# A change to a kernel

A Trainium2 kernel in Tile. Each change is traced through the code before it is run; then its result is given, and at the end why.

## The inputs

From the reference program:

~~~python
D_MODEL = 1024
BATCH = 1
SEQ = 256
DEPTH = 2
MIX_W = D_MODEL // 4
N_BRANCH = 4
CHUNK = 64
EPS = 1e-6
ROPE_BASE = 10000.0
CONV_K = 4
RET_HEADS = 4
RET_DK = MIX_W // RET_HEADS
RET_DV = MIX_W // RET_HEADS
SSD_HEADS = 4
SSD_P = MIX_W // SSD_HEADS
SSD_N = 128
SSD_GROUPS = 2
SSD_CONV_CH = MIX_W + 2 * SSD_GROUPS * SSD_N
GLA_HEADS = 4
GLA_DK = MIX_W // (2 * GLA_HEADS)
GLA_DV = MIX_W // GLA_HEADS
GLA_RANK = 16
GLA_TAU = 16.0
ML_HEADS = 4
ML_DK = MIX_W // ML_HEADS
ML_DV = MIX_W // ML_HEADS
D_FF = 2816
N_EXPERTS = 8
TOP_K = 2
EXPERT_FF = 2816
IN_SIZES = (
    MIX_W, MIX_W, MIX_W, MIX_W,
    MIX_W, SSD_CONV_CH, SSD_HEADS,
    GLA_HEADS * GLA_DK, GLA_HEADS * GLA_DK, MIX_W, MIX_W, GLA_RANK,
    2 * MIX_W, MIX_W, MIX_W, ML_HEADS, ML_HEADS,
    N_BRANCH * D_MODEL,
)
IN_COLS = sum(IN_SIZES)
Q_BLOCK = 128
NEG_INF = -1e30
MLA_HEADS = 8
QK_NOPE = 64
QK_ROPE = 32
V_HEAD = 64
Q_LORA = 256
KV_LORA = 128
ROPE_THETA = 10000.0
POOL_GROUPS = 4
def setup_inputs(seed=0):
    out = dict(first_inputs(seed))
    for name, value in second_inputs(seed + 1).items():
        if name != "x":
            out[name + "_2"] = value
    return out
def setup_inputs(seed=0):
    import zlib
    import numpy as np
    out = dict(_drawn_inputs(seed))
    spreads = {}
    factors = {'ret_norm_g': 4.864,
     'gla_norm_g': 2.789,
     'ml_conv_b': 3.07,
     'ml_b_i': 64.0,
     'ml_norm_g': 8.0,
     'g_cq_2': 5.71,
     'g_ckv_2': 3.471}
    for name, (base, spread) in spreads.items():
        noise = np.random.default_rng([zlib.crc32(name.encode()), seed]).standard_normal(out[name].shape)
        drawn = base * np.exp(spread * noise) if base else spread * noise
        out[name] = jnp.asarray(drawn.astype(out[name].dtype))
    for name, factor in factors.items():
        out[name] = (out[name] * factor).astype(out[name].dtype)
    return out
~~~

## The kernel

This version passes the check below. Parts that the changes do not touch are left out, as marked.

~~~python
# ... lines 1 to 4 stand in the diff
from concourse import mybir
F32 = mybir.dt.float32
F32R = mybir.dt.float32r
I32 = mybir.dt.int32
AF = mybir.ActivationFunctionType
ALU = mybir.AluOpType
AX = mybir.AxisListType
PSUM = bass.MemoryType.PSUM
D = 1024
S = 256
KD = D // 128
# ... lines 16 to 19 left out
KH = 2
K2 = KH // 2
# ... lines 22 to 100 left out
class Net:
    def __init__(self, ctx, tc, A, offs, stop=None):
        self.tc, self.nc, self.A, self.offs, self.stop = tc, tc.nc, A, offs, stop
        nc = tc.nc
        self.const = ctx.enter_context(tc.tile_pool(name="const", bufs=1))
        self.wp = ctx.enter_context(tc.tile_pool(name="wp", bufs=1))
        self.act = ctx.enter_context(tc.tile_pool(name="act", bufs=1))
        self.ps = ctx.enter_context(tc.tile_pool(name="ps", bufs=4, space=PSUM))
        lead = self.const.tile([128, A["lead"].shape[1]], F32, name="lead")
# ... lines 110 to 116 stand in the diff
                for c in range(2):
                    self.sq_half(self.x[t][:, c * 512:(c + 1) * 512], self.xss[t], c)
        nc.sync.dma_start(self.cb, A["cbase"])
        self.C = {}
        for n in CBASE:
            o, w = offs["cbase"][n]
            self.C[n] = self.cb[:, o:o + w]
        self.L = {n: lead[:, o:o + w] for n, (o, w) in offs["lead"].items()}
        self.ident = self.L["ident"]
        self.cone = self.const.tile([128, 1], F32, name="cone1")
        nc.vector.memset(self.cone, 1.0)
    def mm(self, name="mm"):
# ... lines 129 to 151 stand in the diff
        mm(out, a[1], b[0], start=False, stop=False)
        mm(out, a[0], b[1], start=False, stop=stop)
    def split(self, hi, lo, src, scale=None):
        nc = self.nc
        if scale is None:
            nc.scalar.copy(hi, src)
            nc.vector.tensor_tensor(lo, src, hi.bitcast(F32), ALU.subtract)
        else:
            nc.scalar.activation(hi, src, AF.Copy, scale=scale)
            nc.vector.scalar_tensor_tensor(lo, src, scale, hi.bitcast(F32), ALU.mult, ALU.subtract)
    def rstd(self, ss, inv_n, pool, tag, mul=1.0):
        nc = self.nc
        n = ss.shape[-1]
        v, y, u, z = [pool.tile([128, n], F32, tag="rs" + tag + a, name="rs" + a, bufs=2) for a in "vyuz"]
# ... lines 166 to 174 left out
                nc.vector.tensor_scalar(z, y, -mul / 8192.0, None, ALU.mult)
                y = z
            nc.vector.scalar_tensor_tensor(y, u, -c, y, ALU.add, ALU.mult)
# ... lines 178 to 184 stand in the diff
        self.nc.scalar.activation(junk[:, :src.shape[-1]], src, AF.Square, accum_out=ss)
    def sq_half(self, src, ss, c, scale=1.0):
        junk = self.act.tile([128, 512], F32, tag="junk", name="junk", bufs=2)
        self.nc.scalar.activation(junk, src, AF.Square, scale=scale, accum_out=ss[:, c:c + 1])
    def new_ss(self):
        return [self.act.tile([128, 2], F32, tag=f"xss{t}", name="xss", bufs=2) for t in range(2)]
    def rstd_of(self, ss):
        s = self.act.tile([128, 1], F32, tag="nss", name="nss", bufs=2)
        self.tt(s, ss[:, 0:1], ss[:, 1:2], ALU.add)
        return self.rstd(s, 1.0 / D, self.act, "n")
    def norm_begin(self, g):
        self.ng = g
        self.nhT = [self.act.tile([128, KD, S], F32R, tag=f"hT{i}", name=f"hT{i}") for i in range(2)]
    def norm_tile(self, t):
        nc, hT, g = self.nc, self.nhT, self.ng
        ts = slice(t * 128, (t + 1) * 128)
        for q in range(0, KD, 4):
            p = self.sm("pT")
            for k in range(4):
                nc.tensor.transpose(p[:, k * 128:(k + 1) * 128], self.x[t][:, (q + k) * 128:(q + k + 1) * 128],
                                    self.ident)
# ... lines 206 to 216 stand in the diff
                self.tt(s[:, t:t + 1], self.xss[t][:, 0:1], self.xss[t][:, 1:2], ALU.add)
# ... lines 218 to 229 stand in the diff
        self.nc.scalar.activation(out, p, AF.Copy, scale=self.r[t])
    def keep_f(self, out, p):
        n = p.shape[-1] // S
        rb = self.rb[:p.shape[0]]
        if n == 1:
            self.tt(out, p, rb, ALU.mult)
        else:
            self.tt(out.rearrange("p (a s) -> p a s", a=n), p.rearrange("p (a s) -> p a s", a=n),
                    rb.unsqueeze(1).to_broadcast([p.shape[0], n, S]), ALU.mult)
    def to_T(self, hT, h, t, n, scale=None):
# ... lines 240 to 248 left out
    def tok(self, hT, k, t):
        return (hT[0][:, k, t * 128:(t + 1) * 128], hT[1][:, k, t * 128:(t + 1) * 128])
    def gemm(self, hT, src, parts, by_tile=False):
        nc = self.nc
        nK = src.shape[0] // 128
        outs = []
        for p in parts:
            if p[0] == "t":
                outs.append([self.mm(), self.mm()])
            else:
                outs.append(None)
        nf = sum(p[0] == "f" for p in parts)
        fb = self.fb = [self.mm() for _ in range((nf + 1) // 2)]
        j = 0
        for i, p in enumerate(parts):
            if p[0] == "f":
                outs[i] = fb[j // 2][:, (j % 2) * S:(j % 2 + 1) * S]
                j += 1
        if by_tile:
# ... lines 268 to 287 stand in the diff
                if p[0] == "t":
# ... lines 289 to 302 stand in the diff
    def view(t, shape):
        n = int(np.prod(shape[1:]))
        v = t[:shape[0], :n]
        if len(shape) == 3:
            return v.rearrange("p (a b) -> p a b", a=shape[1])
        if len(shape) == 4:
            return v.rearrange("p (a b c) -> p a b c", a=shape[1], b=shape[2])
        return v
# ... lines 311 to 320 left out
        self.nc.scalar.activation(out, src, AF.Tanh, scale=0.5)
        self.nc.vector.scalar_tensor_tensor(out, out, 1.0, src, ALU.add, ALU.mult)
    def log_sig_parts(self, z, tag, scale=1.0):
# ... lines 324 to 328 left out
        nc.scalar.activation(e, e, AF.Exp, scale=-1.0)
# ... lines 330 to 335 left out
        nc.scalar.activation(acc, src, AF.Identity, bias=b, scale=w[:, taps - 1:taps])
# ... lines 337 to 341 left out
    def head_out(self, o, gate, g, tag, add=0.0):
        nc = self.nc
        sq = self.slot([128, 8, 64], "hsq")
        ss = self.T([128, 8], "hss", bufs=2)
# ... lines 346 to 348 left out
        nc.vector.tensor_reduce(ss, sq, AX.X, ALU.add)
        r = self.rstd(ss, 1.0 / 64, self.mx, "h", 0.5)
        self.tt(y, o8, r.unsqueeze(2).to_broadcast([128, 8, 64]), ALU.mult)
# ... lines 352 to 360 stand in the diff
                for t in range(2):
                    nc.tensor.transpose(p[:, k * S + t * 128:k * S + t * 128 + 128],
                                        y[:, t, (q + k) * 128:(q + k + 1) * 128], self.ident)
            if g is None:
                pv = p.rearrange("p (k s) -> p k s", k=2)
                self.split(hl[0][:, q:q + 2, :], hl[1][:, q:q + 2, :], pv)
            else:
                for k in range(2):
                    self.split(hl[0][:, q + k, :], hl[1][:, q + k, :], p[:, k * S:(k + 1) * S],
                               g[:, q + k:q + k + 1])
        return hl
# ... lines 372 to 374 left out
        for n, src in (("q", qk[0]), ("k", qk[1])):
# ... lines 376 to 433 left out
    def ssd(self, szp, xb, bcp, dt):
        nc, K, C = self.nc, self.K, self.C
# ... lines 436 to 439 left out
        for i, src in enumerate(xb + bcp):
# ... lines 441 to 473 left out
        for blk in range(3):
            p = self.sm()
            if blk == 1:
                nc.tensor.matmul(p, C["L"], dta[:, 0].unsqueeze(2).to_broadcast([128, 4, 128]), start=True, stop=False)
                nc.tensor.matmul(p, C["ones"], R[1], start=False, stop=True)
            else:
                nc.tensor.matmul(p, C["L"], R[blk // 2], start=True, stop=True)
            G = self.slot([128, 2, 2, 128], "sG")
            nc.scalar.activation(G.rearrange("p a b c -> p (a b c)"), p, AF.Exp)
            c0 = blk * 128
# ... lines 484 to 505 left out
    def gla(self, qp, kp, vg, gap):
        nc, K, C = self.nc, self.K, self.C
# ... lines 508 to 519 left out
        m0, _, ln = self.log_sig_parts(p[:, :S], "gl", 1.0 / 16)
# ... lines 521 to 526 left out
            nc.tensor.matmul(e2v[:, t, 1], la[:, t], C["L"] if t == 0 else C["U"], start=True, stop=True)
# ... lines 528 to 557 left out
        dg = pdg[:, :128].rearrange("p (t a h) -> p t a h", t=2, a=16)
# ... lines 559 to 569 left out
        A = []
# ... lines 571 to 598 left out
    def mlstm(self, qkp, vo, lf, ip):
        nc, K, C = self.nc, self.K, self.C
# ... lines 601 to 603 left out
        for i, src in enumerate(qkp):
# ... lines 605 to 612 left out
                nc.gpsimd.tensor_scalar(R[t][:, h], C["L"], lf[:, t, h:h + 1], None, ALU.mult)
# ... lines 614 to 617 left out
        nc.tensor.matmul(pc[:, 4:8], C["ones"], lf[:, 0], start=True, stop=False)
        nc.tensor.matmul(pc[:, 4:8], C["U"], lf[:, 1], start=False, stop=True)
        m = self.T([128, 2, 4], "mm_")
        mx = self.T([128, 3, 4], "mmx")
# ... lines 622 to 628 left out
                nc.tensor.matmul(p, C["ones"], R[0], start=True, stop=False)
# ... lines 630 to 669 left out
        for blk in range(3):
# ... lines 671 to 673 left out
            st = self.slot([128, 4, 128], "mst")
# ... lines 675 to 677 left out
        for h in range(4):
            hs = slice(64 * h, 64 * h + 64)
            nc.tensor.matmul(o[:, hs], sT[0][:, h], v[0][:, hs], start=True, stop=True)
        for h in range(4):
            hs = slice(64 * h, 64 * h + 64)
            os_ = slice(256 + 64 * h, 256 + 64 * h + 64)
            nc.tensor.matmul(o[:, os_], sT[1][:, h], v[0][:, hs], start=True, stop=False)
            nc.tensor.matmul(o[:, os_], sT[2][:, h], v[1][:, hs], start=False, stop=True)
        hh = self.slot([128, 8, 64], "mh")
        self.tt(hh, o.rearrange("p (a d) -> p a d", d=64),
# ... lines 688 to 711 stand in the diff
                    nc.vector.scalar_tensor_tensor(mt, g, 1.0, p, ALU.add, ALU.mult)
                else:
                    nc.vector.scalar_tensor_tensor(g, g, 1.0, p, ALU.add, ALU.mult)
                    (nc.vector if last else nc.gpsimd).tensor_tensor(mt, mt, g, ALU.add)
    def accumulate(self, ps, lhs, w, done, nxt=None, late=False, head=0):
        nt = len(ps)
# ... lines 718 to 727 stand in the diff
        for t in range(nt):
            for k in range(head):
                one(k, t, ws[k])
        for k in range(head, tail):
            wt = row(k)
            for t in range(nt):
                one(k, t, wt)
        if nt == 1:
            for c in range(2):
                done(0, c, ps[0][c])
            return
        ws = [row(k) for k in range(tail, nK)]
        if nxt is not None:
            self.norm_begin(nxt)
        def last(t, c):
            for k in range(tail, nK):
                one(k, t, ws[k - tail], (c,))
        with self.tc.manual_schedule(engines={mybir.EngineType.PE}):
# ... lines 746 to 764 stand in the diff
            xs = self.x[t][:, c * 512:(c + 1) * 512]
            if r is None:
# ... lines 767 to 771 left out
    def merged_out(self, merged, w, done, nxt, late):
        nc = self.nc
        mT = {}
        for t in range(2):
            for q in range(2):
                p = self.sm("pT")
                for k in range(4):
                    kk = q * 4 + k
# ... lines 780 to 782 left out
                self.split(mT[t, q][0], mT[t, q][1], p, 0.5)
        ps = [[self.mm() for c in range(2)] for t in range(2)]
        def lhs(k, t):
            ks = slice(k % 4 * 128, k % 4 * 128 + 128)
            return mT[t, k // 4][0][:, ks], mT[t, k // 4][1][:, ks]
        self.accumulate(ps, lhs, w, done, nxt, late, HEAD)
    def mix1(self, l, nxt):
        nc, A = self.nc, self.A
        self.layer = l
        hT = self.hT
# ... lines 793 to 807 stand in the diff
            self.keep_t(gvgs[t], gvg[t], t)
        o = self.gemm(hT, W[:, 2048:2332], [("f", blk(0)), ("f", blk(28)), ("f", blk(156))])
# ... lines 810 to 812 left out
        for t in range(2):
            nc.tensor.transpose(p[:, t * 28:t * 28 + 28], ga[:, t * 128:t * 128 + 128], self.ident[:28, :28])
        s12 = self.T([128, 2, 28], "s12")
        nc.scalar.copy(s12, p[:, :56].rearrange("p (t c) -> p t c", t=2))
        gq = self.T([128, S], "gq")
        gk = self.T([128, S], "gk")
        nc.vector.scalar_tensor_tensor(gq, o[1], 32.0 ** -0.5, self.rb, ALU.mult, ALU.mult)
        self.keep_f(gk, o[2])
        dt, lf, ip = self.small_logs([s12[:, t, 16:20] for t in range(2)], [s12[:, t, 20:28] for t in range(2)])
        y[2] = self.gla(gq, gk, gvgs, ga)
        self.gemm(hT, W[:, 2844:3356], [("f", blk(c)) for c in (0, 128, 256, 384)])
        mq = [self.eslot([128, 2, S], "mqr") for _ in range(2)]
        for i in range(2):
            self.keep_f(mq[i].rearrange("p a s -> p (a s)"), self.fb[i])
        ovo = self.gemm(hT, W[:, 3356:3868], [("t", 0, 512)])[0]
        vo = [self.eslot([128, 512], "mvo") for _ in range(2)]
# ... lines 829 to 835 stand in the diff
            self.keep_t(sz[:, t], o[0][t][:, :S], t)
        xr = [self.eslot([128, 2, S], "sxr") for _ in range(3)]
        self.keep_f(xr[0].rearrange("p a s -> p (a s)"), self.fb[0])
        self.gemm(hT, W[:, 1536:2048], [("f", blk(c)) for c in (0, 128, 256, 384)])
        for i in range(2):
# ... lines 841 to 847 stand in the diff
            self.keep_f(qk[i], self.fb[i])
        rvg = self.gemm(hT, W[:, 512:1024], [("t", 0, 512)])[0]
        vg = [self.eslot([128, 512], "rvg") for _ in range(2)]
# ... lines 851 to 858 stand in the diff
        hT = self.hT
        rb2 = self.rb.unsqueeze(1).to_broadcast([128, 2, S])
        G = [self.T([128, FF // 128, S], f"G{i}", F32R) for i in range(2)]
        ws = [self.wload([w[k0 * 128:(k0 + KH) * 128, :256] for w in (w1, w3)]) for k0 in range(0, KD, KH)]
        ps = [self.mm() for t in range(2)]
# ... lines 864 to 871 stand in the diff
            for b in range(2):
                nc.tensor.transpose(pT[:, b * S + t * 128:b * S + t * 128 + 128], a[:, b * 128:b * 128 + 128],
                                    self.ident)
        self.split(G[0][:, 0:2, :], G[1][:, 0:2, :], pT.rearrange("p (b s) -> p b s", b=2))
        for c0 in range(256, FF, 512):
# ... lines 877 to 888 stand in the diff
                f = c0 // 128 + 2 * b
                self.tt(a, ps[0][b].rearrange("p (b s) -> p b s", b=2), rb2, ALU.mult)
                nc.scalar.activation(a, a, AF.Silu)
                self.tt(a, ps[1][b].rearrange("p (b s) -> p b s", b=2), a, ALU.mult)
                self.split(G[0][:, f:f + 2, :], G[1][:, f:f + 2, :], a)
        py = [[self.mm() for c in range(2)] for t in range(2)]
        self.accumulate(py, lambda k, t: self.tok(G, k, t), w2, done_of(self.r), nxt, late)
    def mmf(self, o, wh, wl, hT, k, start, stop):
        mm = self.nc.tensor.matmul
        xh, xl = hT[0][:, k, :], hT[1][:, k, :]
        mm(o, wh, xh, start=start, stop=False, skip_group_check=True)
        mm(o, wl, xh, start=False, stop=False, skip_group_check=True)
        mm(o, wh, xl, start=False, stop=stop, skip_group_check=True)
    def ffn1(self, l, nxt):
        A = self.A
        self.ffn(A["ffn_w1"][0], A["ffn_w3"][0], A["ffn_w2"][0], self.adder, nxt, False)
    def swiglu(self, hT, w1, w3, w2, done):
        nc = self.nc
        G = [self.T([128, FF // 128, 128], f"G{i}", F32R, bufs=2) for i in range(2)]
        for c0 in range(0, FF, 512):
            n = min(512, FF - c0)
# ... lines 910 to 919 stand in the diff
            self.tt(a[:, :n], ps[1][:, :n], a[:, :n], ALU.mult)
            m = n // 128
            p = self.sm("pT")
            for k in range(m):
                nc.tensor.transpose(p[:, k * 128:(k + 1) * 128], a[:, k * 128:(k + 1) * 128], self.ident)
            f0 = c0 // 128
            self.split(G[0][:, f0:f0 + m, :], G[1][:, f0:f0 + m, :], p[:, :n].rearrange("p (k i) -> p k i", k=m))
        py = [[self.mm() for c in range(2)]]
        self.accumulate(py, lambda k, t: (G[0][:, k, :], G[1][:, k, :]), w2, done)
    def route(self, hT):
        nc, C = self.nc, self.C
# ... lines 931 to 946 left out
        lo = lg.unsqueeze(2).to_broadcast(shp)
# ... lines 948 to 956 left out
        mx = self.T([128, 2], "lmx")
# ... lines 958 to 967 left out
        nc.tensor.matmul(p[:, 8:16], C["ones"], sel[:, 0], start=True, stop=False)
        nc.tensor.matmul(p[:, 8:16], C["U"], sel[:, 1], start=False, stop=True)
        nc.tensor.matmul(p[:, 16:24], C["ones"], sel[:, 0], start=True, stop=False)
        nc.tensor.matmul(p[:, 16:24], C["ones"], sel[:, 1], start=False, stop=True)
# ... lines 972 to 978 left out
    def expert(self, e, base, hs, sel, gate, pos):
        nc, A = self.nc, self.A
        P = self.T([128, 2, 128], "oh", F32R, bufs=2)
        ps = pos
        if base:
            ps = self.T([128, 2, 8], "posb", bufs=2)
# ... lines 985 to 994 left out
        for c in range(2):
            p = self.sm()
            cs = slice(c * 512, (c + 1) * 512)
# ... lines 998 to 1014 left out
    def moe(self, l):
        nc, tc = self.nc, self.tc
        sel, gate, pos, ci = self.route(self.hT)
        g = self.gain(self.A["ffn_norm_g"][l])
        h = []
        for t in range(2):
            f = self.act.tile([128, D], F32, tag="h", name="h", bufs=2)
            h.append([self.T([128, D], f"hs{i}", F32R, bufs=2) for i in range(2)])
            nc.vector.scalar_tensor_tensor(f, self.x[t], self.r[t], g, ALU.mult, ALU.mult)
            self.split(h[t][0], h[t][1], f)
        for e in range(NE):
            self.expert(e, 0, h, sel, gate, pos)
        if OVERFLOW:
            with tc.If(nc.values_load(ci[0:1, 0:1], min_val=0, max_val=S) > CAP):
                for e in range(NE):
                    self.expert(e, 128, h, sel, gate, pos)
# ... lines 1031 to 1040 stand in the diff
            self.sumsq(cin[t][:, 256:384], ss[:, 2 + t:3 + t], ckv[:, t])
        nc.vector.tensor_scalar(ss[:, 2:4], ss[:, 2:4], 2.0, None, ALU.mult)
        r = self.rstd(ss, 1.0 / 256, self.mx, "c")
        for t in range(2):
# ... lines 1045 to 1051 stand in the diff
            nc.tensor.transpose(p[:, t * 128:t * 128 + 128], ckv[:, t], self.ident)
        self.split(ckT[0], ckT[1], p[:, :S], gk[:, 0:1])
        cos = K["mcos"].rearrange("p (t d) -> p t d", t=2)
        sin = K["msin"].rearrange("p (t d) -> p t d", t=2)
        def rope(dst, src, t, n):
# ... lines 1057 to 1059 left out
            w = self.T([128, 4, 4, 16], "rp", bufs=2)
            self.tt(w[:, 0, :n], src[:, :, 0:16], c, ALU.mult)
            self.tt(w[:, 1, :n], src[:, :, 16:32], s, ALU.mult)
            self.tt(w[:, 2, :n], src[:, :, 16:32], c, ALU.mult)
# ... lines 1064 to 1085 stand in the diff
                rope(q[:, :, 64:], q[:, :, 64:], t, 4)
                nc.gpsimd.tensor_copy(kk[:, :, 64:], kr.to_broadcast([128, 4, 32]))
                for dst, src in ((qT, q), (kT, kk)):
# ... lines 1089 to 1095 stand in the diff
        sums = self.T([128, 2, 8], "ssum")
        pT = {}
        for t in range(2):
            nj = 128 * (t + 1)
            per = 512 // nj
            for h0 in range(0, 8, per):
                p = self.sm()
                pv = p.rearrange("p (h j) -> p h j", h=per)
                for h in range(per):
                    for jt in range(t + 1):
                        hd = h0 + h
                        nc.tensor.matmul(pv[:, h, jt * 128:jt * 128 + 128], qT[t, hd // 4][:, hd % 4],
                                         kT[jt, hd // 4][:, hd % 4], start=True, stop=jt < t)
                    nc.tensor.matmul(pv[:, h, nj - 128:], self.mrow[:, 0:128], self.mrow[:, 128:256],
# ... lines 1110 to 1116 stand in the diff
                                         scale=scale, accum_out=sums[:, t, hd:hd + 1])
# ... lines 1118 to 1131 stand in the diff
                    nc.tensor.matmul(o[:, h * 64:h * 64 + 64], pT[t, h, jt], v[jt][:, h], start=jt == 0, stop=jt == t)
            self.tt(y, o.rearrange("p (h d) -> p h d", h=8), sums[:, t].unsqueeze(2).to_broadcast([128, 8, 64]),
                    ALU.mult)
            yl.append(y)
        yT = [self.T([128, 4, S], f"yaT{i}", F32R) for i in range(2)]
        for t in range(2):
            self.to_T(yT, yl[t].rearrange("p h d -> p (h d)"), t, 4)
        return yT
    def pool(self, z):
        nc, K = self.nc, self.K
        W = 16 + S
# ... lines 1143 to 1216 left out
    def post_norm(self, g, last=False, r=None):
# ... lines 1218 to 1221 left out
        def done(t, c, p):
            cs = slice(c * 512, (c + 1) * 512)
# ... lines 1224 to 1229 left out
            if c == 1:
                rs = self.rstd_of(ss[t])
                for c in range(2):
                    cs = slice(c * 512, (c + 1) * 512)
                    xs = self.x[t][:, cs]
                    nc.vector.scalar_tensor_tensor(xs, f[t][:, cs], rs[:, 0:1], xs, ALU.mult, ALU.add)
                    if last:
                        nc.sync.dma_start(self.A["out"][t * 128:(t + 1) * 128, cs], xs)
# ... lines 1238 to 1240 left out
    def mix2(self, l, nxt):
        nc, A = self.nc, self.A
        self.layer = l
        hT = self.hT
        W = A["w_in_2"][l]
        def blk(c0):
# ... lines 1247 to 1255 stand in the diff
            self.keep_t(cin[t], o[t][:, :416], t)
        o = self.gemm(hT, W[:, 416:928], [("t", 256, 256), ("f", blk(0)), ("f", blk(128))])
        su = self.eslot([128, 2, 256], "su")
        sv = self.eslot([128, 2, 256], "sv")
        for t in range(2):
            self.keep_t(su[:, t], o[0][t][:, :256], t)
        y[1] = self.pool(self.fb[0].rearrange("p (b s) -> p b s", b=2))
        y[0] = self.mla(cin, l)
        o = self.gemm(hT, W[:, 928:1440], [("t", 0, 256), ("f", blk(256)), ("f", blk(384))])
        for t in range(2):
# ... lines 1266 to 1272 stand in the diff
        self.keep_f(cc.rearrange("p b s -> p (b s)"), self.fb[0])
# ... lines 1274 to 1282 stand in the diff
        g = self.gain(A["g_post_ffn"][l])
        self.ffn(A["w_ffn_gate"][l], A["w_ffn_up"][l], A["w_ffn_down"][l],
                 lambda r: self.post_norm(g, nxt is None and self.stop is None, r), nxt, True)
    def load_consts(self, pool, names, key):
        t = pool.tile([128, self.A[key].shape[1]], F32, name=key)
        self.nc.sync.dma_start(t, self.A[key])
        self.K = {n: t[:, self.offs[key][n][0]:sum(self.offs[key][n])] for n in names}
    def load_params(self, pool, key):
        self.pp = pool.tile([128, self.A[key].shape[1]], F32, name=key)
        self.nc.sync.dma_start(self.pp, self.A[key])
        self.pp_name = key
    def phase(self, name, f, *a):
        with self.tc.tile_pool(name=name, bufs=1) as self.mx:
# ... lines 1296 to 1300 left out
    def first(self):
        tc, nc = self.tc, self.nc
        with tc.tile_pool(name="one", bufs=1) as pool:
            self.load_params(pool, "pone")
            L = self.L
# ... lines 1306 to 1308 left out
            if self.phase("mix1_1", self.mix1, 1, L["ffn_norm_g1"]) or self.phase("moe", self.moe, 1):
                return True
        return False
    def final_norm(self):
        nc = self.nc
        gb = self.gain(self.A["final_norm_g"])
        gg = self.T([128, KD], "gg")
        self.tt(gg, self.L["final_norm_g"], self.L["g_pre_mix_20"], ALU.mult)
        r = self.T([128, 2], "r1")
# ... lines 1318 to 1324 stand in the diff
            for t in range(2):
                for c in range(2):
                    cs = slice(c * 512, (c + 1) * 512)
                    self.sq_half(self.x[t][:, cs], s1[t], c)
                    self.tt(xg[t][:, cs], self.x[t][:, cs], gb[:, cs], ALU.mult)
                    self.sq_half(xg[t][:, cs], s2[t], c)
# ... lines 1331 to 1340 left out
    def second(self):
        with self.tc.tile_pool(name="two", bufs=1) as pool:
# ... lines 1343 to 1348 left out
            L = self.L
            for l in range(2):
                if self.phase(f"mix2_{l}", self.mix2, l, L[f"g_pre_ffn_2{l}"]):
                    return
# ... lines 1353 to 1359 stand in the diff
            self.norm_scale()
        if not self.only2:
            if self.first():
# ... lines 1363 to 1366 left out
        if self.stop is not None:
            self.finish()
OVERFLOW = True
CAP = 128
# ... lines 1371 to 1380 stand in the diff
_W = ["w_in", "w_branch", "w_out", "ffn_w1", "ffn_w3", "ffn_w2", "moe_w1", "moe_w3", "moe_w2", "mix_norm_g",
      "ffn_norm_g", "final_norm_g"]
_W2 = ["w_in", "w_uq", "w_ukv", "w_br_a", "w_br_b", "w_br_c", "w_br_d", "w_out", "w_ffn_gate", "w_ffn_up",
# ... lines 1384 to 1407 left out
def build(tc, aps, offs, names, stop=None, only2=False):
    with ExitStack() as ctx:
        A = {k: aps[k] for k in ("lead", "cbase", "cone", "ctwo", "pone", "ptwo", "x", "out")}
# ... lines 1411 to 1414 left out
def kernel(**inputs):
# ... lines 1416 to 1420 left out
    for n, a in arr.items():
        feed[f"in_{n}"] = a
        aps[n] = nc.dram_tensor(f"in_{n}", a.shape, mybir.dt.from_np(a.dtype), kind="ExternalInput").ap()
    aps["out"] = nc.dram_tensor("out_x", (S, D), F32, kind="ExternalOutput").ap()
# ... lines 1425 to 1428 left out
~~~

## The check

Each version is built for the chip and then run in the instruction-level simulator with its race detector on. The run must end, and the outputs must be finite and agree with the reference within bounds. A version can fail by a data race, a semaphore race, a deadlock, NaN or inf, wrong values, a read of memory that it has not written, or a refusal by the build. The simulator fills memory that was never written with NaN and refuses most reads of bytes that still belong to an earlier tile. Tile gives a tile its slot at its first write; tiles of one tag take their slots in the order in which the code first writes them, while other ready work may be reordered; a deadlock over slots is found when the kernel is built.

## Change 1, to the kernel above

~~~diff
--- before.py
+++ after.py
@@ -1,4 +1,4 @@
-from contextlib import ExitStack
+from contextlib import ExitStack, contextmanager
 import numpy as np
 import concourse.bass as bass
 import concourse.tile as tile
@@ -110,7 +110,7 @@
         self.x = [self.const.tile([128, D], F32, name=f"x{t}") for t in range(2)]
         self.xss = self.new_ss()
         self.cb = self.const.tile([128, A["cbase"].shape[1]], F32, name="cbase")
-        with tc.high_priority():
+        with self.prio(XPRIO):
             nc.sync.dma_start(lead, A["lead"])
             for t in range(2):
                 nc.sync.dma_start(self.x[t], A["x"][t * 128:(t + 1) * 128, :])
@@ -129,23 +129,35 @@
         return self.ps.tile([128, 512], F32, tag="mm", name=name)
     def sm(self, name="sm"):
         return self.ps.tile([128, 512], F32, tag="sm", name=name)
-    def wload(self, src):
+    def wload(self, src, width=512):
         nc = self.nc
         srcs = src if isinstance(src, list) else [src]
         k = srcs[0].shape[0] // 128
         n = sum(a.shape[1] for a in srcs)
-        with self.tc.high_priority():
+        out = []
+        with self.prio(WPRIO):
             raw = self.wp.tile([128, RAWCOLS], F32, tag="raw", name="raw", bufs=RAWBUFS)
-            hi = self.wp.tile([128, RAWCOLS], F32R, tag="whi", name="whi", bufs=SPBUFS)
-            lo = self.wp.tile([128, RAWCOLS], F32R, tag="wlo", name="wlo", bufs=SPBUFS)
             rv = raw[:, :k * n].rearrange("p (k c) -> p k c", k=k)
             c = 0
             for a in srcs:
                 nc.sync.dma_start(rv[:, :, c:c + a.shape[1]], a.rearrange("(k p) c -> p k c", p=128))
                 c += a.shape[1]
-            self.split(hi[:, :k * n], lo[:, :k * n], raw[:, :k * n])
-        return (hi[:, :k * n].rearrange("p (k c) -> p k c", k=k),
-                lo[:, :k * n].rearrange("p (k c) -> p k c", k=k))
+            for kk in range(k):
+                row = []
+                for c in range(0, n, width):
+                    m = min(width, n - c)
+                    hi = self.wp.tile([128, 512], F32R, tag="whi", name="whi", bufs=SPBUFS)
+                    lo = self.wp.tile([128, 512], F32R, tag="wlo", name="wlo", bufs=SPBUFS)
+                    self.split(hi[:, :m], lo[:, :m], rv[:, kk, c:c + m])
+                    row.append((hi, lo))
+                out.append(row)
+        return out
+    @contextmanager
+    def prio(self, p):
+        old = self.tc.cur_priority
+        self.tc.cur_priority = p
+        yield
+        self.tc.cur_priority = old
     def mm3(self, out, a, b, start, stop):
         mm = self.nc.tensor.matmul
         mm(out, a[0], b[0], start=start, stop=False)
@@ -178,7 +190,7 @@
         return y
     def gain(self, src):
         g = self.T([128, D], "gain")
-        with self.tc.high_priority():
+        with self.prio(CPRIO):
             self.nc.sync.dma_start(g, src.partition_broadcast(128))
         return g
     def sumsq(self, src, ss, junk):
@@ -206,11 +218,9 @@
             for k in range(4):
                 self.split(hT[0][:, q + k, ts], hT[1][:, q + k, ts], p[:, k * 128:(k + 1) * 128],
                            g[:, q + k:q + k + 1])
-    def norm_scale(self, rs=None):
+    def norm_scale(self, rs=None, feat=True):
         nc = self.nc
         rr = self.act.tile([128, 4], F32, tag="rr", name="rr", bufs=2)
-        rb = self.act.tile([128, S], F32, tag="rb", name="rb", bufs=2)
-        dg = self.act.tile([128, S], F32, tag="dg", name="dg")
         if rs is None:
             s = self.act.tile([128, 2], F32, tag="nss2", name="nss2", bufs=2)
             for t in range(2):
@@ -218,12 +228,16 @@
             rs = self.rstd(s, 1.0 / D, self.act, "n2")
         nc.vector.tensor_copy(rr[:, :2], rs)
         nc.vector.tensor_scalar(rr[:, 2:], rs, 0.5, None, ALU.mult)
-        for t in range(2):
-            nc.vector.tensor_scalar(dg[:, t * 128:(t + 1) * 128], self.ident, rr[:, t:t + 1], None, ALU.mult)
-        p = self.sm("prb")
-        nc.tensor.matmul(p[:, :S], self.C["ones"], dg, start=True, stop=True)
-        nc.scalar.copy(rb, p[:, :S])
-        self.hT, self.rr, self.rb = self.nhT, rr, rb
+        if feat:
+            rb = self.act.tile([128, S], F32, tag="rb", name="rb", bufs=2)
+            dg = self.act.tile([128, S], F32, tag="dg", name="dg")
+            for t in range(2):
+                nc.vector.tensor_scalar(dg[:, t * 128:(t + 1) * 128], self.ident, rr[:, t:t + 1], None, ALU.mult)
+            p = self.sm("prb")
+            nc.tensor.matmul(p[:, :S], self.C["ones"], dg, start=True, stop=True)
+            nc.scalar.copy(rb, p[:, :S])
+            self.rb = rb
+        self.hT, self.rr = self.nhT, rr
         self.r = [rr[:, t:t + 1] for t in range(2)]
         self.rh = [rr[:, 2 + t:3 + t] for t in range(2)]
     def keep_t(self, out, p, t):
@@ -268,20 +282,20 @@
             ws = [self.wload(src[k0 * 128:(k0 + KH) * 128, :]) for k0 in range(0, nK, KH)]
             for t in range(2):
                 for k in range(nK):
-                    hi, lo = ws[k // KH]
+                    hi, lo = ws[k // KH][k % KH][0]
                     for p, o in zip(parts, outs):
                         cs = slice(p[1], p[1] + p[2])
-                        self.mm3(o[t][:, :p[2]], self.tok(hT, k, t), (hi[:, k % KH, cs], lo[:, k % KH, cs]),
-                                 k == 0, k == nK - 1)
+                        self.mm3(o[t][:, :p[2]], self.tok(hT, k, t), (hi[:, cs], lo[:, cs]), k == 0, k == nK - 1)
             return outs
         for k0 in range(0, nK, KH):
             nk = min(KH, nK - k0)
-            hi, lo = self.wload(src[k0 * 128:(k0 + nk) * 128, :])
-            self.gemm_half(hT, hi, lo, k0, nk, nK, parts, outs)
+            w = self.wload(src[k0 * 128:(k0 + nk) * 128, :])
+            self.gemm_half(hT, w, k0, nk, nK, parts, outs)
         return outs
-    def gemm_half(self, hT, hi, lo, k0, nk, nK, parts, outs):
+    def gemm_half(self, hT, w, k0, nk, nK, parts, outs):
         for kk in range(nk):
             k = k0 + kk
+            hi, lo = w[kk][0]
             st, sp = k == 0, k == nK - 1
             jf = 0
             for p, o in zip(parts, outs):
@@ -289,14 +303,16 @@
                     c0, n = p[1], p[2]
                     for t in range(2):
                         self.mm3(o[t][:, :n], self.tok(hT, k, t),
-                                 (hi[:, kk, c0:c0 + n], lo[:, kk, c0:c0 + n]), st, sp)
+                                 (hi[:, c0:c0 + n], lo[:, c0:c0 + n]), st, sp)
                 else:
-                    self.mmf(o, p[1](hi[:, kk, :]), p[1](lo[:, kk, :]), hT, k, st and jf % 2 == 0, sp)
+                    self.mmf(o, p[1](hi), p[1](lo), hT, k, st and jf % 2 == 0, sp)
                     jf += 1
     def T(self, shape, tag, dt=F32, bufs=1):
         return self.mx.tile(shape, dt, tag=tag, name=tag, bufs=bufs)
     def slot(self, shape, name):
-        return self.view(self.mx.tile([128, 512], F32, tag="slot", name=name, bufs=NSLOT), shape)
+        return self.view(self.mx.tile([128, 512], F32, tag="slot", name=name, bufs=self.nslot), shape)
+    def mslot(self, shape, name):
+        return self.view(self.mx.tile([128, 512], F32, tag="mslot", name=name, bufs=NMSLOT), shape)
     def eslot(self, shape, name):
         return self.view(self.mx.tile([128, 512], F32, tag="eslot", name=name, bufs=NESLOT), shape)
     @staticmethod
@@ -352,9 +368,9 @@
         yf = y.rearrange("p a d -> p (a d)")
         nc.vector.scalar_tensor_tensor(yf, gate, add, yf, ALU.add, ALU.mult)
         return self.br_T(y.rearrange("p (t a) d -> p t (a d)", t=2), g, 2, tag)
-    def br_T(self, y, g, n, tag):
-        nc = self.nc
-        hl = [self.T([128, n, S], f"{tag}{i}", F32R) for i in range(2)]
+    def br_T(self, y, g, n, tag, width=0):
+        nc = self.nc
+        hl = [self.T([128, max(n, width), S], f"{tag}{i}", F32R) for i in range(2)]
         for q in range(0, n, 2):
             p = self.sm("pT")
             for k in range(2):
@@ -688,24 +704,23 @@
                 den.rearrange("p t h -> p (t h)").unsqueeze(2).to_broadcast([128, 8, 64]), ALU.mult)
         return self.head_out(hh.rearrange("p a d -> p (a d)"), gate.rearrange("p t c -> p (t c)"),
                              self.P("ml_norm_g"), "ym", 1.0)
-    def gate_merge(self, hT, wg, first, last, yT, wbr, nk, merged):
-        nc = self.nc
+    def gates(self, wg):
         sig = []
         for c in range(2):
-            o = self.gemm(hT, wg[:, c * 512:(c + 1) * 512], [("t", 0, 512)])[0]
+            o = self.gemm(self.hT, wg[:, c * 512:(c + 1) * 512], [("t", 0, 512)])[0]
             for t in range(2):
                 g = self.T([128, 512], "gate", bufs=NGATE)
-                nc.scalar.activation(g, o[t], AF.Tanh, scale=self.rh[t])
+                self.nc.scalar.activation(g, o[t], AF.Tanh, scale=self.rh[t])
                 sig.append(g)
-        y = yT()
+        return sig
+    def merge(self, sig, y, wbr, nk, merged, first, last):
+        nc = self.nc
         ws = [self.wload(wbr[k0 * 128:(k0 + K2) * 128, :]) for k0 in range(0, nk, K2)]
         for t in range(2):
             for c in range(2):
                 p = self.mm()
                 for k in range(nk):
-                    hi, lo = ws[k // K2]
-                    self.mm3(p, self.tok(y, k, t), (hi[:, k % K2, c * 512:(c + 1) * 512],
-                                                    lo[:, k % K2, c * 512:(c + 1) * 512]), k == 0, k == nk - 1)
+                    self.mm3(p, self.tok(y, k, t), ws[k // K2][k % K2][c], k == 0, k == nk - 1)
                 g = sig[c * 2 + t]
                 mt = merged[t][:, c * 512:(c + 1) * 512]
                 if first:
@@ -718,10 +733,8 @@
         nK = w.shape[0] // 128
         tail = nK - (LATE if late else TAIL) if nt > 1 else nK
         def one(k, t, wt, cs=(0, 1)):
-            hi, lo = wt
             for c in cs:
-                cc = slice(c * 512, (c + 1) * 512)
-                self.mm3(ps[t][c], lhs(k, t), (hi[:, 0, cc], lo[:, 0, cc]), k == 0, k == nK - 1)
+                self.mm3(ps[t][c], lhs(k, t), wt[0][c], k == 0, k == nK - 1)
         def row(k):
             return self.wload(w[k * 128:(k + 1) * 128, :])
         ws = [row(k) for k in range(head)]
@@ -746,19 +759,19 @@
             for t in range(nt):
                 last(t, 0)
                 if t == 1 and nxt is not None and not late:
-                    with self.tc.high_priority():
+                    with self.prio(CPRIO):
                         self.norm_tile(0)
                 last(t, 1)
-                with self.tc.high_priority():
+                with self.prio(CPRIO):
                     for c in range(2):
                         done(t, c, ps[t][c])
             if nxt is not None:
-                with self.tc.high_priority():
+                with self.prio(CPRIO):
                     for t in range(0 if late else 1, 2):
                         self.norm_tile(t)
         if nxt is not None:
-            with self.tc.high_priority():
-                self.norm_scale()
+            with self.prio(CPRIO):
+                self.norm_scale(feat=nxt is not self.L["ffn_norm_g1"])
     def adder(self, r=None):
         self.xss = self.new_ss()
         def done(t, c, p):
@@ -793,15 +806,17 @@
         W = A["w_in"][l]
         def blk(c0):
             return lambda w: w[:, c0:c0 + 128]
+        self.nslot = NSLOT
         self.load_consts(self.mx, CONE, "cone")
         self.convh = self.T([128, 50], "convh")
         o = self.offs["pone"][f"ssd_conv_b{l}"][0]
         nc.vector.tensor_scalar(self.convh, self.pp[:, o:o + 50], 0.5, None, ALU.mult)
         merged = [self.act.tile([128, D], F32, tag="h", name=f"mg{t}", bufs=2) for t in range(2)]
+        y, sig = {}, {}
+        def gates(n):
+            sig[n] = self.gates(W[:, 3868 + n * 1024:3868 + (n + 1) * 1024])
         def merge(n, first=False):
-            self.gate_merge(hT, W[:, 3868 + n * 1024:3868 + (n + 1) * 1024], first, n == 0, lambda: y[n],
-                            A["w_branch"][l, n], 2, merged)
-        y = {}
+            self.merge(sig[n], y[n], A["w_branch"][l, n], 2, merged, first, n == 0)
         gvg = self.gemm(hT, W[:, 2332:2844], [("t", 0, 512)], True)[0]
         gvgs = [self.eslot([128, 512], "gvgs") for _ in range(2)]
         for t in range(2):
@@ -829,7 +844,7 @@
         for t in range(2):
             self.keep_t(vo[t], ovo[t], t)
         y[3] = self.mlstm([mq[i // 2][:, i % 2] for i in range(4)], vo, lf, ip)
-        merge(2, True)
+        gates(2)
         o = self.gemm(hT, W[:, 1024:1536], [("t", 0, 256), ("f", blk(256)), ("f", blk(384))])
         sz = self.eslot([128, 2, S], "szr")
         for t in range(2):
@@ -841,7 +856,7 @@
             self.keep_f(xr[1 + i].rearrange("p a s -> p (a s)"), self.fb[i])
         y[1] = self.ssd([sz[:, t] for t in range(2)], [xr[0][:, 0], xr[0][:, 1]],
                         [xr[1 + i // 2][:, i % 2] for i in range(4)], dt)
-        merge(3)
+        merge(2, True)
         self.gemm(hT, W[:, 0:512], [("f", blk(c)) for c in (0, 128, 256, 384)])
         qk = [self.eslot([128, 512], "rqk") for _ in range(2)]
         for i in range(2):
@@ -851,8 +866,9 @@
         for t in range(2):
             self.keep_t(vg[t], rvg[t], t)
         y[0] = self.retention(qk, vg)
-        merge(1)
-        merge(0)
+        for n in (3, 1, 0):
+            gates(n)
+            merge(n)
         self.merged_out(merged, A["w_out"][l], self.adder(), nxt, False)
     def ffn(self, w1, w3, w2, done_of, nxt, late):
         nc = self.nc
@@ -864,8 +880,7 @@
         pT = self.sm("pT")
         for t in range(2):
             for k in range(KD):
-                hi, lo = ws[k // KH]
-                self.mm3(ps[t], self.tok(hT, k, t), (hi[:, k % KH], lo[:, k % KH]), k == 0, k == KD - 1)
+                self.mm3(ps[t], self.tok(hT, k, t), ws[k // KH][k % KH][0], k == 0, k == KD - 1)
             a = self.T([128, 256], "ffa1", bufs=2)
             nc.scalar.activation(a, ps[t][:, :256], AF.Silu, scale=self.r[t])
             self.tt(a, ps[t][:, 256:], a, ALU.mult)
@@ -877,12 +892,13 @@
             ps = [[self.mm(), self.sm()] for m in range(2)]
             for k0 in range(0, KD, KH):
                 for m, w in enumerate((w1, w3)):
-                    hi, lo = self.wload(w[k0 * 128:(k0 + KH) * 128, c0:c0 + 512])
+                    wt = self.wload(w[k0 * 128:(k0 + KH) * 128, c0:c0 + 512])
                     for kk in range(KH):
                         k = k0 + kk
+                        hi, lo = wt[kk][0]
                         for b in range(4):
                             bs = slice(b * 128, b * 128 + 128)
-                            self.mmf(ps[m][b // 2][:, b % 2 * S:b % 2 * S + S], hi[:, kk, bs], lo[:, kk, bs],
+                            self.mmf(ps[m][b // 2][:, b % 2 * S:b % 2 * S + S], hi[:, bs], lo[:, bs],
                                      hT, k, k == 0 and b % 2 == 0, k == KD - 1)
             for b in range(2):
                 a = self.T([128, 2, S], "ffa", bufs=2)
@@ -910,10 +926,11 @@
             ps = [self.mm() for m in range(2)]
             for k0 in range(0, KD, KH):
                 for m, w in enumerate((w1, w3)):
-                    hi, lo = self.wload(w[k0 * 128:(k0 + KH) * 128, c0:c0 + n])
+                    wt = self.wload(w[k0 * 128:(k0 + KH) * 128, c0:c0 + n])
                     for kk in range(KH):
                         k = k0 + kk
-                        self.mm3(ps[m][:, :n], (hT[0][:, k], hT[1][:, k]), (hi[:, kk], lo[:, kk]),
+                        hi, lo = wt[kk][0]
+                        self.mm3(ps[m][:, :n], (hT[0][:, k], hT[1][:, k]), (hi[:, :n], lo[:, :n]),
                                  k == 0, k == KD - 1)
             a = self.T([128, 512], "ffa", bufs=2)
             nc.scalar.activation(a[:, :n], ps[0][:, :n], AF.Silu)
@@ -1031,10 +1048,10 @@
     def mla(self, cin, l):
         nc, A = self.nc, self.A
         K = self.K
-        wq = [self.wload(A["w_uq"][l, k * 128:(k + 1) * 128, :]) for k in range(2)]
-        wkv = self.wload(A["w_ukv"][l])
-        cq = self.slot([128, 2, 256], "cq")
-        ckv = self.slot([128, 2, 128], "ckv")
+        wq = [self.wload(A["w_uq"][l, k * 128:(k + 1) * 128, :], 384)[0] for k in range(2)]
+        wkv = self.wload(A["w_ukv"][l])[0]
+        cq = self.mslot([128, 2, 256], "cq")
+        ckv = self.mslot([128, 2, 128], "ckv")
         ss = self.T([128, 4], "css")
         for t in range(2):
             self.sumsq(cin[t][:, :256], ss[:, t:t + 1], cq[:, t])
@@ -1045,7 +1062,7 @@
             nc.vector.tensor_scalar(cq[:, t], cin[t][:, :256], r[:, t:t + 1], None, ALU.mult)
             nc.vector.tensor_scalar(ckv[:, t], cin[t][:, 256:384], r[:, 2 + t:3 + t], None, ALU.mult)
         gq, gk = self.P("g_cq"), self.P("g_ckv")
-        cqT = self.br_T(cq, gq, 2, "ycT")
+        cqT = self.br_T(cq, gq, 2, "yaT", 4)
         ckT = [self.T([128, S], f"ckT{i}", F32R) for i in range(2)]
         p = self.sm("pT")
         for t in range(2):
@@ -1064,22 +1081,21 @@
             self.tt(w[:, 3, :n], src[:, :, 0:16], s, ALU.mult)
             self.tt(dst[:, :, 0:16], w[:, 0, :n], w[:, 1, :n], ALU.subtract)
             self.tt(dst[:, :, 16:32], w[:, 2, :n], w[:, 3, :n], ALU.add)
-        qT, kT, v = {}, {}, [self.slot([128, 8, 64], "mlv") for _ in range(2)]
+        qT, kT, v = {}, {}, [self.mslot([128, 8, 64], "mlv") for _ in range(2)]
         for t in range(2):
             kr = self.T([128, 1, 32], "krr", bufs=2)
             rope(kr, cin[t][:, 384:416].unsqueeze(1), t, 1)
             for hh in range(2):
-                q = self.slot([128, 4, 96], "mq")
-                kk = self.slot([128, 4, 96], "mk")
+                q = self.mslot([128, 4, 96], "mq")
+                kk = self.mslot([128, 4, 96], "mk")
                 p = self.sm()
                 for k in range(2):
-                    cs = slice(hh * 384, hh * 384 + 384)
-                    self.mm3(p[:, :384], self.tok(cqT, k, t), (wq[k][0][:, 0, cs], wq[k][1][:, 0, cs]), k == 0, k == 1)
+                    hi, lo = wq[k][hh]
+                    self.mm3(p[:, :384], self.tok(cqT, k, t), (hi[:, :384], lo[:, :384]), k == 0, k == 1)
                 nc.scalar.copy(q, p[:, :384].rearrange("p (h d) -> p h d", d=96))
                 p = self.sm()
-                cs = slice(hh * 512, hh * 512 + 512)
                 tk = slice(t * 128, t * 128 + 128)
-                self.mm3(p, (ckT[0][:, tk], ckT[1][:, tk]), (wkv[0][:, 0, cs], wkv[1][:, 0, cs]), True, True)
+                self.mm3(p, (ckT[0][:, tk], ckT[1][:, tk]), wkv[hh], True, True)
                 pv = p.rearrange("p (h d) -> p h d", d=128)
                 nc.scalar.copy(kk[:, :, :64], pv[:, :, :64])
                 nc.scalar.copy(v[t][:, 4 * hh:4 * hh + 4], pv[:, :, 64:])
@@ -1089,7 +1105,7 @@
                     p = self.sm("pT")
                     for h in range(4):
                         nc.tensor.transpose(p[:96, h * 128:h * 128 + 128], src[:, h], self.ident)
-                    d = dst[t, hh] = self.slot([96, 4, 128], "mT")
+                    d = dst[t, hh] = self.mslot([96, 4, 128], "mT")
                     nc.scalar.copy(d, p[:96].rearrange("p (h i) -> p h i", h=4))
         scale = 96.0 ** -0.5
         mx = self.T([128, 2, 8], "smx")
@@ -1110,7 +1126,7 @@
                                      start=False, stop=True)
                 nc.vector.tensor_reduce(mx[:, t, h0:h0 + per], pv, AX.X, ALU.max)
                 nc.vector.tensor_scalar(mx[:, t, h0:h0 + per], mx[:, t, h0:h0 + per], -scale, None, ALU.mult)
-                pr = self.slot([128, 512], "prob")
+                pr = self.mslot([128, 512], "prob")
                 for h in range(per):
                     hd = h0 + h
                     nc.scalar.activation(pr[:, h * nj:h * nj + nj], pv[:, h], AF.Exp, bias=mx[:, t, hd:hd + 1],
@@ -1118,14 +1134,14 @@
                 pp = self.sm("pT")
                 for a in range(4):
                     nc.tensor.transpose(pp[:, a * 128:a * 128 + 128], pr[:, a * 128:a * 128 + 128], self.ident)
-                ppT = self.slot([128, 4, 128], "ppT")
+                ppT = self.mslot([128, 4, 128], "ppT")
                 nc.scalar.copy(ppT.rearrange("p a i -> p (a i)"), pp)
                 for a in range(4):
                     pT[t, h0 + a * 128 // nj, (a * 128 % nj) // 128] = ppT[:, a]
         nc.vector.reciprocal(sums, sums)
         yl = []
         for t in range(2):
-            y = self.slot([128, 8, 64], "ya")
+            y = self.mslot([128, 8, 64], "ya")
             o = self.sm("mlo")
             for h in range(8):
                 for jt in range(t + 1):
@@ -1247,9 +1263,14 @@
             return lambda w: w[:, c0:c0 + 128]
         merged = [self.act.tile([128, D], F32, tag="h", name=f"mg{t}", bufs=2) for t in range(2)]
         y = {}
-        def merge(n, w, nk, first=False):
-            self.gate_merge(hT, W[:, 1952 + n * 1024:1952 + (n + 1) * 1024], first, n == 0, lambda: y[n], A[w][l], nk,
-                            merged)
+        self.nslot = NSLOT2
+        br = {0: ("w_br_a", 4), 1: ("w_br_b", 2), 2: ("w_br_c", 2), 3: ("w_br_d", 2)}
+        sig = {}
+        def gates(n):
+            sig[n] = self.gates(W[:, 1952 + n * 1024:1952 + (n + 1) * 1024])
+        def merge(n, first=False):
+            w, nk = br[n]
+            self.merge(sig[n], y[n], A[w][l], nk, merged, first, n == 0)
         o = self.gemm(hT, W[:, 0:416], [("t", 0, 416)], True)[0]
         cin = [self.eslot([128, 416], "cin") for _ in range(2)]
         for t in range(2):
@@ -1266,7 +1287,6 @@
             self.keep_t(sv[:, t], o[0][t][:, :256], t)
         cb = self.eslot([128, 2, S], "cvb")
         self.keep_f(cb.rearrange("p b s -> p (b s)"), self.fb[0])
-        merge(1, "w_br_b", 2, True)
         y[2] = self.sgu(su, sv)
         self.gemm(hT, W[:, 1440:1952], [("f", blk(c)) for c in (0, 128, 256, 384)])
         cc = self.eslot([128, 2, S], "cvc")
@@ -1274,9 +1294,9 @@
         rb2 = self.rb.unsqueeze(1).to_broadcast([128, 2, S])
         nc.gpsimd.tensor_tensor(cc, cc, rb2, ALU.mult)
         y[3] = self.convb(cb, cc, self.fb[1].rearrange("p (b s) -> p b s", b=2))
-        merge(2, "w_br_c", 2)
-        merge(3, "w_br_d", 2)
-        merge(0, "w_br_a", 4)
+        for n in (1, 2, 3, 0):
+            gates(n)
+            merge(n, n == 1)
         self.merged_out(merged, A["w_out_2"][l], self.post_norm(self.gain(A["g_post_mix"][l])), nxt, True)
     def ffn2(self, l, nxt):
         A = self.A
@@ -1318,7 +1338,7 @@
         s1, s2 = self.new_ss(), [self.T([128, 2], f"fss{t}") for t in range(2)]
         ss = [self.T([128, 2], f"fs{i}") for i in range(2)]
         xg = [self.T([128, D], "xg", bufs=2) for t in range(2)]
-        with self.tc.high_priority():
+        with self.prio(CPRIO):
             self.norm_begin(gg)
             for t in range(2):
                 self.norm_tile(t)
@@ -1353,7 +1373,7 @@
                 if self.phase(f"ffn2_{l}", self.ffn2, l, None if l else L["g_pre_mix_21"]):
                     return
     def run(self):
-        with self.tc.high_priority():
+        with self.prio(CPRIO):
             self.norm_begin(self.L["g_pre_mix_20" if self.only2 else "mix_norm_g0"])
             for t in range(2):
                 self.norm_tile(t)
@@ -1371,10 +1391,15 @@
 RAWCOLS = 512 * KH
 NSLOT = 12
 NESLOT = 8
+NSLOT2 = 6
+NMSLOT = 10
 NGATE = 4
 NPD = 4
 RAWBUFS = 8
-SPBUFS = 4
+SPBUFS = 8
+WPRIO = 5
+XPRIO = -100000
+CPRIO = -1
 TAIL = 3
 LATE = 4
 HEAD = 3
~~~

### Trace

1. Hunks in order.
 - Import: `contextmanager` is added.
 - Constructor: the x load moves to `prio(XPRIO)`.
 - `wload`: one `raw` tile, then per row and per `width` columns one `whi`/`wlo` tile of 512 columns. It returns a list of rows of pairs. `prio` saves and restores `tc.cur_priority`.
 - `gain`: priority only.
 - `norm_scale`: `rb`, `dg` and the `prb` bank are built only if `feat`.
 - `gemm`, `gemm_half`: index rows of the new list.
 - `slot` takes `self.nslot`; `mslot` is a new tag with `NMSLOT` buffers.
 - `br_T`: a `width` argument widens the tile.
 - `gate_merge` becomes `gates` and `merge`.
 - `accumulate`: new indexing, priorities, and `feat`.
 - `mix1`: gates and merges are reordered.
 - `ffn`, `swiglu`: indexing.
 - `mla`: weights by half, `mslot` for every temporary, `yaT` for cqT.
 - `mix2`: all merges move to the end.
 - `final_norm`, `run`: priority.
 - Constants: `NSLOT2 = 6`, `NMSLOT = 10`, `SPBUFS = 8`.

2. `wload` indices. For k=2, n=512, the inner loop gives one (hi, lo) per row, so `ws[k // KH][k % KH][0]` names row k: k=0 is ws[0][0], k=3 is ws[1][1], k=7 is ws[3][1]. For a 1024-column row there are two pairs, and `wt[0][c]` takes columns c*512 onward. The loop variable `c` is reused after the DMA loop is done with it. With `width` 384 and n=768, c is 0 and 384, and `hi[:, :384]` is exactly what the split wrote. In `swiglu` the last block has n = 2816-2560 = 256, and `hi[:, :n]` reads 256 written columns. In `ffn` the first weights are 256+256 = 512 columns, so the whole tile is written. The values agree.

3. Are eight `whi` slots enough? `by_tile` holds 4 wloads x 2 rows = 8. `ffn`'s first block holds 4 x 2 = 8. `merge` with nk=4 and K2=1 holds 4 rows x 2 halves = 8. The `accumulate` tail with LATE=4 holds 8; the head with HEAD=3 holds 6. `mla` holds 2x2 + 2 = 6, and no other `wload` is needed before those matmuls finish. Each demand is at most 8, and each set is read by work that needs no later weight tile. Bytes per tag are unchanged: 4 x 1024 columns against 8 x 512.

4. `gates` in `mix1`: `gates(2)` takes four `gate` tiles, held until `merge(2, True)`. No other `gates` call lies between. Then each n in (3, 1, 0) takes four and `merge(n)` frees them. NGATE=4 covers it. `first` is true for n=2, so `mt` is written before it is read; the final n=0 sets `last`. In `mix2` the order (1, 2, 3, 0) sets `first` at n=1 and `last` at 0. The y entries for 1, 2, 3 and 0 are assigned above the loop.

5. `feat` is false only where `nxt` is `L["ffn_norm_g1"]`, the norm before `moe`. The printed part of `moe` uses `self.hT`, `self.r` and `self.x`; `route` is partly left out. No printed read of `rb` occurs there.

6. cqT on tag `yaT`: the shape is [128, 4, S] both times with bufs=1. The last reads of cqT are the q matmuls, before yT is written in code order, and those matmuls do not depend on yT. Only columns 0:2 are written and `tok(cqT, k, t)` reads k=0, 1. This closes.

7. `mslot` in `mla`, ten slots. Which tiles live together? `cq` and `ckv` are read last by the transposes to cqT and ckT, so they go. The two `mlv` tiles are written in the hh loop and read by the PV matmuls at the end. Each (t, hh) adds `mq`, `mk` and two kept `mT` tiles. At (1, 1): v 2 + six mT = 8; q is 9, kk is 10. The q transposes into PSUM release q, whose slot qT[1,1] takes; then kk's goes to kT[1,1]. The loop ends with v 2 + qT 4 + kT 4 = 10: all slots full, yet no stall so far.

8. The softmax loop, t=0: nj=128, per=4, two groups. Group h0=0 puts scores in `p = self.sm()` from qT[0,0] and kT[0,0]. That is the last read of qT[0,0], so one slot frees. `pr` takes it; its transposes into `pp = self.sm("pT")` free it; `ppT` takes it and is kept through `pT[t, ...] = ppT[:, a]`. Group h0=4 does the same with qT[0,1]. Held now: v 2, qT[1,0] and qT[1,1], kT 4, ppT 2 = 10.

9. t=1: nj=256, per=2, groups h0=0, 2, 4, 6. Group h0=0 reads `qT[t, hd // 4]` with hd=0, 1: qT[1,0], kT[0,0], kT[1,0]. All three are read again by h0=2 (hd=2, 3, hd // 4 = 0), so this group frees nothing. `pr = self.mslot([128, 512], "prob")` then needs an eleventh slot for its first write, the Exp.

10. Can other work free one?
 - kT[0,1], kT[1,1] and qT[1,1] wait for h0=4 and 6.
 - qT[1,0], kT[0,0] and kT[1,0] wait for the scores of h0=2. Those write a new `self.sm()` tile. `sm` gives every name the one tag "sm", and tiles of a tag are first written in code order, so the p of h0=2 comes after `pp` of h0=0. That `pp` is written by transposes of the `pr` that has no slot.
 - ppT of t=0 and v wait for the PV matmuls into `o = self.sm("mlo")`, later still in the same tag.

 The circle is pr(h0=0) -> slot -> scores of h0=2 -> pp(h0=0) -> pr(h0=0). No schedule breaks it, since four PSUM buffers do not alter the first-write order.

11. Cross-check against the old constant: with `slot` at 12 the same state leaves two free, so pr and then ppT fit, and h0=2's scores release three tiles. The count of ten is thus consistent with the passing code and two short of its pool.

12. Other places. `mslot` is used nowhere else, so no earlier tile lends space. `NSLOT2 = 6` serves `pool`, `sgu` and `convb`, whose bodies are left out. The SBUF total cannot be formed from the printed lines: `mix2` gains 6+10-12 = 4 tiles of 2 KiB. The change of `cur_priority` alters order only; dependencies still follow tile accesses.

13. Weighing: step 10 is a slot cycle on every schedule, in `mix2`'s `mla`, found while building. Space refusal and the unseen bodies are only possibilities. The forecast is that the build reports a deadlock over the `mslot` tag, with `prob` at t=1, h0=0 never receiving a slot.

Verdict before the run: it deadlocks (chance of passing: 4 in 100).

### Result

The version deadlocked.

~~~text
DeadlockException: Deadlock detected!
Tile prob_29239 (needed by I-29240, InstActivation from kernel.py::1132) is waiting for a slot of tag 'mslot' of pool 'mix2_0' (bufs=10); all of that tag's slots are held by mT_29058, mT_29096, mT_29135, mT_29142, mT_29173, mT_29180, mlv_29012, mlv_29013, ppT_29205, ppT_29228.
Tile whi_30235 (needed by I-30237, InstTensorCopy from kernel.py::169) is waiting for a slot of tag 'whi' (without tag= or offset=, a tile's tag is its name) of pool 'wp' (bufs=8); all of that tag's slots are held by whi_30133, whi_30137, whi_30143, whi_30147, whi_30191, whi_30195, whi_30213, whi_30217.
Tile raw_30433 (needed by I-30434, InstDMACopy from kernel.py::143) is waiting for a slot of tag 'raw' (without tag= or offset=, a tile's tag is its name) of pool 'wp' (bufs=8); all of that tag's slots are held by raw_30233, raw_30255, raw_30283, raw_30305, raw_30327, raw_30349, raw_30375, raw_30385.
If the tiles on a line above must be live at the same time, raise bufs= for their tag or give some of them another tag.
  line 1450, in kernel: with tile.TileContext(nc, schedule_with_timeline_sim=True) as tc:
~~~

## Trying a fix

Steps 8 to 10 found this fault: prob_29239 is `pr` at t=1, h0=0, and the ten holders are two mlv, six mT and two ppT. A repair must give `pr` a slot outside the full `mslot` tag. The `slot` tag of six buffers already exists, so moving `pr` there adds no bytes, unlike raising `NMSLOT`.

~~~diff
--- before.py
+++ after.py
@@ -1127,5 +1127,5 @@
                 nc.vector.tensor_reduce(mx[:, t, h0:h0 + per], pv, AX.X, ALU.max)
                 nc.vector.tensor_scalar(mx[:, t, h0:h0 + per], mx[:, t, h0:h0 + per], -scale, None, ALU.mult)
-                pr = self.mslot([128, 512], "prob")
+                pr = self.slot([128, 512], "prob")
                 for h in range(per):
                     hd = h0 + h
~~~

With `pr` in `slot`, `pp` of h0=0 gets written. The scores of h0=2 then take another `sm` buffer, and their last reads free qT[1,0], kT[0,0] and kT[1,0], so the waiting `ppT` gets a slot. Later live counts peak at ten, including both `ya` tiles. The `slot` tiles of `pool` precede `prob` in code, those of `sgu` and `convb` follow. The left-out bodies against `NSLOT2 = 6` and the SBUF total, unchanged by the patch, remain the risks. Chance of passing: 77 in 100.

The patched version passed the check.

The run confirms that `prob` on `slot` lifts the deadlock, and that six `slot` buffers and the space suffice; the patched version was not run on a chip. The patch cures the fault but gives up part of the split of tags: `prob` now shares `slot` with `pool`, `sgu` and `convb`. "A repair must give `pr` a slot outside the full `mslot` tag" is too strong: by the count, `NMSLOT = 11` would also serve, if its further 2 KiB per partition fit (not run).

## Why change 1 failed

The rule that decides, stated with the check, is that tiles of one tag are first written in code order. In PSUM tag "sm" it keeps the h0=2 scores, whose reads would free the next `mslot` tiles, behind the `pp` that needs the waiting `pr`.

Before the change the same lines took their tiles from tag "slot" with `NSLOT = 12`, which left two free here.

On a chip. The build stops while the instructions are being ordered, so no program exists and nothing reaches a chip.

The trace in hindsight. Steps 8 to 10 decided it: they hold, and step 13 named the tile that blocked.

One false step, harmless: step 1 says "`mslot` for every temporary", but `css`, `krr`, `rp`, `ckT`, `smx` and `ssum` still use `self.T`; only the `slot` calls moved.

Step 12 left `pool`, `sgu`, `convb` and the SBUF total open because their lines are left out. The patched version passes with `NSLOT2 = 6` and `NMSLOT = 10`, so both counts and the space hold once `prob` is in `slot`. Step 3's eight `whi` slots also pass there; the `whi` and `raw` lines of the message were likely consequences.

To carry over. When a change moves tiles to a tag with fewer buffers, count the live tiles at each new first write, and check whether the work that would free the next slot itself depends on the waiting tile, be it through data or through the first-write order of any tag, in SBUF or in PSUM.
